# A change to a kernel

A Trainium2 kernel in Tile for eight cores. Each change is traced through the code before it is run; then its result is given, and at the end why.

## The inputs

From the reference program:

~~~python
D_MODEL = 1024
BATCH = 1
SEQ = 1024
DEPTH = 1
GRID_W = 64
CTX_LEN = 256
N_HEADS = 8
HEAD_DIM = 64
V_DIM = 2 * HEAD_DIM
QK_W = N_HEADS * 2 * HEAD_DIM
ATTN_W = N_HEADS * V_DIM
S5_W = 512
S5_GROUP = 16
S5_GROUPS = S5_W // S5_GROUP
S5_STATE = 64
D_FF = 2816
CONV_W = 3
Q_BLOCK = 128
ROPE_THETA = 10000.0
EPS = 1e-6
MIN_NEG_RE = -1e-4
Q_OFF = 0
K_OFF = QK_W
V_OFF = 2 * QK_W
U_OFF = 2 * QK_W + ATTN_W
G_OFF = U_OFF + S5_W
N_IN = G_OFF + 2 * D_MODEL
kernel_name = 'hybrid_s5_diffattn_convffn_block'
_first_inputs = setup_float32
_narrow_inputs = setup_float32
~~~

## The kernel

This version passes the check below. Parts that the changes do not touch are left out, as marked.

~~~python
import math
import numpy as np
import ml_dtypes
import concourse.bass as bass
import concourse.tile as tile
from concourse import mybir
F32 = mybir.dt.float32
BF = mybir.dt.bfloat16
F16 = mybir.dt.float16
I32 = mybir.dt.int32
ORDERED = {mybir.EngineType.PE, mybir.EngineType.Activation, mybir.EngineType.DVE}
AF = mybir.ActivationFunctionType
OP = mybir.AluOpType
AX = mybir.AxisListType
GROUPS = [list(range(8))]
ALL = ("core_a", "core_b", "hbm")
EPS = 1e-6
TWO_PI = 6.2831850
MAGIC = 12582912.0
NRING1 = 8
NTMP = 10
NS5 = 5
DBG = None
def dbg(name, ap):
    if DBG is not None:
        DBG(name, ap)
def input_shard_spec():
    return {
        "c": (None, ALL),
# ... lines 30 to 40 left out
def _tables():
# ... lines 42 to 49 left out
    perm = np.zeros((128, 128), np.float32)
# ... lines 51 to 55 left out
    blk = np.kron(np.eye(2), np.full((64, 64), 1.0 / 64))
    eye = np.eye(128)
    two = np.zeros((128, 128))
# ... lines 59 to 61 left out
    for p in range(32):
        sel[p, p % 2] = 1.0
    cb = np.stack([eye, blk, two, np.ones((128, 128)), sel], 1).astype(ml_dtypes.bfloat16)
    ch = np.stack([eye, perm], 1).astype(np.float16)
    cf = np.zeros((128, 192), np.float32)
    cf[:, 0:9] = np.arange(9)
    cf[:, 9:18] = 8 - np.arange(9)
    cf[:, 18:178] = np.arange(160)
    pc = np.zeros((8, 128, 4), np.float32)
# ... lines 71 to 78 left out
def kernel(tc, ins, outs):
# ... lines 80 to 86 left out
    pid = nc.sync.partition_id()
    ppid = nc.gpsimd.partition_id()
    sy, ac, ve, po, pe = nc.sync, nc.scalar, nc.vector, nc.gpsimd, nc.tensor
    guards = {}
    def opn(key, g):
        guards[key] = g
        return g.__enter__()
    def cls(key):
        guards.pop(key).__exit__(None, None, None)
    P = opn("keep", tc.sbuf_pool(name="keep", bufs=1))
    R1 = opn("ring", tc.sbuf_pool(name="ring", bufs=1))
    T = opn("tmp", tc.sbuf_pool(name="tmp", bufs=1, side="right"))
    M = opn("mid", tc.sbuf_pool(name="mid", bufs=1, side="right"))
    A = opn("pa", tc.sbuf_pool(name="pa", bufs=1, side="right"))
    ring_src = [(R1, NRING1)]
    ring_n = [0]
    def ring():
        ring_n[0] += 1
        return R1.tile([128, 4096], BF, name="ring", tag="ring", bufs=NRING1)
    def ring2():
        return FIN.tile([128, 8192], BF, name="og", tag="og", bufs=2)
    def kt(shape, dt, name):
        return P.tile(shape, dt, name=name)
    def mt(shape, dt, name):
        return M.tile(shape, dt, name=name)
    def at(shape, dt, name):
        return A.tile(shape, dt, name=name)
    def tmp(shape, dt, name):
        n = 1
        for v in shape[1:]:
            n *= v
        size = {F32: 4, BF: 2, F16: 2}[dt]
        t = T.tile([128, 2560 // size], dt, name=name, tag="t25", bufs=NTMP)
        v = t[0:shape[0], 0:n]
        if len(shape) == 3:
            v = v.rearrange("p (a b) -> p a b", a=shape[1])
        elif len(shape) == 4:
            v = v.rearrange("p (a b c) -> p a b c", a=shape[1], b=shape[2])
        return v
    def stmp(shape, dt, name):
        n = 1
        for v in shape[1:]:
            n *= v
        size = {F32: 4, BF: 2, F16: 2}[dt]
        t = T.tile([128, 1280 // size], dt, name=name, tag="s5t", bufs=NS5)
        v = t[0:shape[0], 0:n]
        if len(shape) == 3:
            v = v.rearrange("p (a b) -> p a b", a=shape[1])
        elif len(shape) == 4:
            v = v.rearrange("p (a b c) -> p a b c", a=shape[1], b=shape[2])
        return v
    def pool_ps(name):
        return opn("psum", tc.psum_pool(name=name, bufs=1, reuse_waits="tile"))
    def gather(dst, src, pattern):
        with tc.collective(replica_groups=GROUPS, shared_outs=[dst], sems=1) as cc:
            (recv,) = cc.sems
            cc.remote_dma_broadcast_einops(dst, src, remote_sem=recv, repeat=pattern)
            cc.wait_inc(recv, 16, acquire=[dst])
    def alltoall(dst, src, pattern="R P S F -> S P R F"):
        with tc.collective(replica_groups=GROUPS, shared_outs=[dst], sems=1) as cc:
            (recv,) = cc.sems
            cc.remote_dma_broadcast_einops(dst, src, remote_sem=recv, rearrange=pattern)
            cc.wait_inc(recv, 16, acquire=[dst])
    PSP = pool_ps("ps0")
    def pst(shape, dt, tag, bufs):
        return PSP.tile(shape, dt, name=tag, tag=tag, bufs=bufs)
# ... lines 153 to 155 left out
    sy.dma_start(out=ccol[:, 0:1], in_=ins["c"][:, :].rearrange("o c -> c o"))
    sy.dma_start(out=ccol[:, 1:2], in_=ins["c_ctx"][:].unsqueeze(1))
    ada1 = ring()
    for i in range(2):
        sy.dma_start(out=ada1[:, i * 1024:(i + 1) * 1024], in_=ins["ada_w"][0, :, i * 1024:(i + 1) * 1024])
    cb = kt([128, 5, 128], BF, "cb")
    ch = kt([128, 2, 128], F16, "ch")
    cf = kt([128, 192], F32, "cf")
    idb, blk, two, ones, sel = [cb[:, i] for i in range(5)]
    idh, perm = ch[:, 0], ch[:, 1]
    ac.dma_start(out=ch[:], in_=ch_d[:, :, :])
    ac.dma_start(out=cb[:], in_=cb_d[:, :, :])
    xs = {}
    def xload(t):
        if t >= 10:
            return
        xs[t] = tmp([128, 1024], BF, "xs")
        src = ins["ctx"][0, t * 128:(t + 1) * 128, :] if t < 2 else ins["x"][0, (t - 2) * 128:(t - 1) * 128, :]
        sy.dma_start(out=xs[t], in_=src)
# ... lines 175 to 177 left out
    sy.dma_start(out=packA[0:48, :], in_=ins["ada_b"][0].rearrange("(a b) -> a b", b=128))
    sy.dma_start(out=packA[48:56, :], in_=ins["norm1_w"][0].rearrange("(a b) -> a b", b=128))
    sy.dma_start(out=packA[56:57, :].rearrange("o (u p) -> o u p", u=2), in_=ins["q_norm_w"][:, :].unsqueeze(1).to_broadcast([1, 2, 64]))
    sy.dma_start(out=packA[57:58, :].rearrange("o (u p) -> o u p", u=2), in_=ins["k_norm_w"][:, :].unsqueeze(1).to_broadcast([1, 2, 64]))
    for t in range(4, 7):
        xload(t)
    s5r = at([4, 2, 128], BF, "s5r")
    po.dma_start(out=s5r[:, 0, :], in_=ins["s5_a_re"][0].rearrange("d (r g) p -> (d r) (g p)", g=2))
    po.dma_start(out=s5r[:, 1, :], in_=ins["s5_a_im"][0].rearrange("d (r g) p -> (d r) (g p)", g=2))
    sdt = at([4, 2], BF, "sdt")
    po.dma_start(out=sdt[:], in_=ins["s5_log_dt"][0].rearrange("d (r g) -> (d r) g", g=2))
    po.dma_start(out=cf[:], in_=cf_d[:, :])
# ... lines 190 to 193 left out
    epst = kt([128, 2], F32, "epst")
    ve.memset(epst[:, 0:1], EPS)
    ve.memset(epst[:, 1:2], 64 * EPS)
    def rsqrt(dst, src, scratch):
        ve.tensor_scalar(out=dst.bitcast(I32), in0=src.bitcast(I32), scalar1=1, scalar2=None, op0=OP.logical_shift_right)
        ve.tensor_scalar(out=dst.bitcast(I32), in0=dst.bitcast(I32), scalar1=-1, scalar2=0x5F3759DF, op0=OP.mult, op1=OP.add)
        for _ in range(2):
            ve.tensor_tensor(out=scratch, in0=dst, in1=dst, op=OP.mult)
            ve.scalar_tensor_tensor(out=scratch, in0=scratch, scalar=-0.5, in1=src, op0=OP.mult, op1=OP.mult)
            ve.scalar_tensor_tensor(out=dst, in0=scratch, scalar=1.5, in1=dst, op0=OP.add, op1=OP.mult)
    hT = at([128, 8, 1280], F16, "hT")
# ... lines 205 to 216 left out
    adab, n1, qnw, knw = pcol[:, 0:48], pcol[:, 48:56], pcol[:, 56:57], pcol[:, 57:58]
    def stat(i):
        a, b = 2 * i, 2 * i + 1
        ac.activation(out=junkA[:], in_=xs[a], func=AF.Square, accum_out=ssq[:, a:a + 1])
        ve.scalar_tensor_tensor(out=junkV[:], in0=xs[b], scalar=1.0, in1=xs[b], op0=OP.mult, op1=OP.mult, accum_out=ssq[:, b:b + 1])
        ac.activation(out=rs[:, a:b + 1], in_=ssq[:, a:b + 1], func=AF.Sqrt, scale=1.0 / 1024, bias=epst[:, 0:1])
    def trans(i):
        a, b = 2 * i, 2 * i + 1
        ve.reciprocal(out=rs[:, a:b + 1], in_=rs[:, a:b + 1])
        tps = []
        for t in (a, b):
            xn = tmp([128, 1024], F16, "xn")
            xload(t + 7)
            ve.tensor_scalar(out=xn, in0=xs[t], scalar1=rs[:, t:t + 1], scalar2=None, op0=OP.mult)
            tp = pst([128, 8, 128], F16, "t1", 3)
            for k in range(8):
                pe.transpose(out=tp[:, k], in_=xn[:, k * 128:(k + 1) * 128], identity=idh)
            tps.append(tp)
        ac.copy(out=hT[:, :, a * 128:(a + 1) * 128], in_=tps[0][:])
        ve.tensor_copy(out=hT[:, :, b * 128:(b + 1) * 128], in_=tps[1][:])
    def modulate(c0, n, acts):
        ci = 1 if c0 == 0 else 0
        for k in range(8):
            if k in acts:
                ac.activation(out=hT[:, k, c0:c0 + n], in_=hT[:, k, c0:c0 + n], func=AF.Identity, scale=mm1[:, k, ci:ci + 1], bias=m1[:, 0, k, ci:ci + 1])
            else:
                ve.tensor_scalar(out=hT[:, k, c0:c0 + n], in0=hT[:, k, c0:c0 + n], scalar1=mm1[:, k, ci:ci + 1],
                                 scalar2=m1[:, 0, k, ci:ci + 1], op0=OP.mult, op1=OP.add)
    with tc.manual_schedule(engines=ORDERED):
        ac.activation(out=cs[:, 0], in_=epst[:], func=AF.Tanh)
        ac.activation(out=cs[:, 0], in_=ccol[:], func=AF.Tanh, scale=0.5)
        ve.tensor_scalar(out=cs[:, 1], in0=cs[:, 0], scalar1=0.5, scalar2=0.5, op0=OP.mult, op1=OP.add)
        ve.tensor_tensor(out=sil[:], in0=cs[:, 1], in1=ccol[:], op=OP.mult)
# ... lines 250 to 259 left out
        stat(1)
        trans(0)
        stat(2)
        trans(1)
        ps = pst([128, 128], BF, "t1", 3)
        pe.transpose(out=ps[:, 0:58], in_=packA[:], identity=idb[0:58, 0:58])
        ve.tensor_copy(out=pcol[:], in_=ps[:, 0:58])
        stat(3)
        trans(2)
        ps = pst([128, 16, 2], F32, "mm", 4)
        for k in range(16):
            pe.matmul(ps[:, k, :], lhsT=mall1[:, k * 128:(k + 1) * 128], rhs=sel[0:16, 0:2], start=True, stop=True)
        ve.tensor_tensor(out=m1[:], in0=ps[:].rearrange("p (s k) c -> p s k c", s=2),
                         in1=adab[:, 0:16].rearrange("p (s k) -> p s k", s=2).unsqueeze(3).to_broadcast([128, 2, 8, 2]), op=OP.add)
        ve.scalar_tensor_tensor(out=mm1[:], in0=m1[:, 1], scalar=1.0, in1=n1.unsqueeze(2).to_broadcast([128, 8, 2]), op0=OP.add, op1=OP.mult)
        modulate(0, 256, (7,))
        stat(4)
        trans(3)
        modulate(256, 512, (5, 7))
        trans(4)
        modulate(768, 512, (5, 7))
    rq_w = at([128, 2, 128], F16, "rq_w")
    po.tensor_scalar(out=rq_w[:, 0], in0=perm, scalar1=qnw, scalar2=None, op0=OP.mult)
    po.tensor_scalar(out=rq_w[:, 1], in0=perm, scalar1=knw, scalar2=None, op0=OP.mult)
    wz = at([128, 8, 448], BF, "wz")
    def wslice(c0, n):
        return ins["w_in"][0, :, bass.ds(c0 + pid * n, n)].rearrange("(k p) n -> p k n", p=128)
    sy.dma_start(out=wz[:, :, 384:448], in_=wslice(3072, 64))
    sy.dma_start(out=wz[:, :, 128:256], in_=wslice(1024, 128))
    sy.dma_start(out=wz[:, :, 0:128], in_=wslice(0, 128))
    sy.dma_start(out=wz[:, :, 256:384], in_=wslice(2048, 128))
    rope = at([128, 2, 1024], F32, "rope")
    sy.dma_start(out=rope[:], in_=rope_d[:, :, :])
    lamr = at([1, 256], BF, "lamr")
    for i, n in enumerate(("lam_q1", "lam_k1", "lam_q2", "lam_k2")):
        sy.dma_start(out=lamr[:, i * 64:(i + 1) * 64], in_=ins[n][:, :])
# ... lines 296 to 300 left out
    sy.dma_start(out=drow[:], in_=ins["s5_d"][:, :])
    pack = at([57, 128], BF, "pack")
    sy.dma_start(out=pack[0:8, :], in_=ins["norm2_w"][0].rearrange("(a b) -> a b", b=128))
    sy.dma_start(out=pack[8:12, :], in_=ins["glu_b"][0].rearrange("(a b) -> a b", b=128))
    sy.dma_start(out=pack[12:56, :], in_=ins["conv_b"][0].rearrange("(a b) -> a b", b=128))
    sy.dma_start(out=pack[56:57, :], in_=ins["subln_w"][:, :])
    pack2 = at([88, 128], BF, "pack2")
    sy.dma_start(out=pack2[:], in_=ins["conv_w"][0, 0:2].rearrange("j (a b) -> (j a) b", b=128))
    pack3 = at([44, 128], BF, "pack3")
    sy.dma_start(out=pack3[:], in_=ins["conv_w"][0, 2].rearrange("(a b) -> a b", b=128))
    rows = kt([1, 2048], BF, "rows")
    sy.dma_start(out=rows[0:1, :], in_=ins["b_gate"][:, :])
    ada2 = ring()
    sy.dma_start(out=ada2[:], in_=ins["ada_w"][0, :, 2048:6144])
    hown = kt([128, 8, 128], F16, "hown")
    po.tensor_copy(out=hown[:], in_=hT[:, :, bass.ds(256 + ppid * 128, 128)])
    dbg("hT", hT[:])
    qz = mt([128, 2, 1024], F16, "qz")
    po.memset(qz[64:128, 0, :], 0.0)
    po.memset(qz[0:64, 1, :], 0.0)
    kT = mt([128, 1280], F16, "kT")
    vt = mt([128, 10, 128], BF, "vt")
    rqs = mt([128, 8, 2], F32, "rqs")
# ... lines 324 to 326 left out
    for t in range(8):
        for k in range(8):
            pe.matmul(ups[0:32, t, :], lhsT=hT[:, k, t:256:8], rhs=wz[:, k, 384:448], start=(k == 0), stop=(k == 7))
    ac.copy(out=utc[:], in_=ups[0:32].rearrange("p t (g c) -> p g t c", g=4))
    def qk(isq, t0, n):
        w0 = 0 if isq else 128
        nw = qnw if isq else knw
        z = pst([128, 512], F32, "mm", 4)
        for k in range(8):
            pe.matmul(z[:, 0:n], lhsT=wz[:, k, w0:w0 + 128], rhs=hT[:, k, t0:t0 + n], start=(k == 0), stop=(k == 7))
        z16 = tmp([128, 512], F16, "z16")
        ac.copy(out=z16[:, 0:n], in_=z[:, 0:n])
        sq = tmp([128, 512], BF, "sq")
        ac.activation(out=sq[:, 0:n], in_=z[:, 0:n], func=AF.Square)
        if isq:
            for j in range(4):
                pe.matmul(psv[:, (t0 - 256) // 128 + j, :], lhsT=sq[:, j * 128:(j + 1) * 128], rhs=two[:, 0:2], start=True, stop=True)
        else:
            var = pst([128, 512], F32, "mm", 4)
            pe.matmul(var[:, 0:n], lhsT=blk, rhs=sq[:, 0:n], start=True, stop=True)
            rst = tmp([128, 512], F32, "rst")
            ac.activation(out=rst[:, 0:n], in_=var[:, 0:n], func=AF.Sqrt, bias=epst[:, 0:1])
            ve.reciprocal(out=rst[:, 0:n], in_=rst[:, 0:n])
        if t0 == 0:
            ve.scalar_tensor_tensor(out=kT[:, 0:n], in0=z16[:, 0:n], scalar=nw, in1=rst[:, 0:n], op0=OP.mult, op1=OP.mult)
            return
        rot = pst([128, 512], F32, "mm", 4)
        pe.matmul(rot[:], lhsT=rq_w[:, 0 if isq else 1], rhs=z16, start=True, stop=True)
        ta = tmp([128, 512], F32, "ta")
        tb = tmp([128, 512], F32, "tb")
        r0 = t0 - 256
        ve.scalar_tensor_tensor(out=ta, in0=z16, scalar=nw, in1=rope[:, 0, r0:r0 + 512], op0=OP.mult, op1=OP.mult)
        ve.tensor_tensor(out=tb, in0=rot[:], in1=rope[:, 1, r0:r0 + 512], op=OP.mult)
        if isq:
            for m in range(2):
                h = slice(64 * m, 64 * m + 64)
                po.tensor_tensor(out=qz[h, m, r0:r0 + 512], in0=ta[h], in1=tb[h], op=OP.add)
        else:
            ve.tensor_tensor(out=ta, in0=ta, in1=tb, op=OP.add)
            ve.tensor_tensor(out=kT[:, t0:t0 + 512], in0=ta, in1=rst, op=OP.mult)
    qk(False, 0, 256)
    qk(False, 256, 512)
    psv = pst([128, 8, 2], F32, "sv", 1)
    qk(True, 256, 512)
    qk(False, 768, 512)
    for g0 in (0, 4, 8):
        g1 = min(g0 + 4, 10)
        ps = pst([128, 4, 128], F32, "mm", 4)
        for t in range(g0, g1):
            for k in range(8):
                pe.matmul(ps[:, t - g0, :], lhsT=hT[:, k, t * 128:(t + 1) * 128], rhs=wz[:, k, 256:384], start=(k == 0), stop=(k == 7))
        ac.copy(out=vt[:, g0:g1, :], in_=ps[:, 0:g1 - g0, :])
    qk(True, 768, 512)
    ac.activation(out=rqs[:], in_=psv[:], func=AF.Sqrt, bias=epst[:, 1:2], scale=64.0)
    ve.reciprocal(out=rqs[:], in_=rqs[:])
    ups = pst([128, 8, 64], F32, "mm", 4)
    for t in range(8):
        for k in range(8):
            pe.matmul(ups[:, t, :], lhsT=hT[:, k, 256 + t:1280:8], rhs=wz[:, k, 384:448], start=(k == 0), stop=(k == 7))
    ac.copy(out=utm[:], in_=ups[:].rearrange("p t (g c) -> p g t c", g=4))
# ... lines 387 to 391 left out
        ps = pst([128, 512], F32, "mm", 4)
        pe.matmul(ps[0:1, :], lhsT=sil[:, 0:1], rhs=ada2[:, n * 512:(n + 1) * 512], start=True, stop=True)
        (ac.copy if n % 2 else ve.tensor_copy)(out=mrow2[0:1, n * 512:(n + 1) * 512], in_=ps[0:1, :])
    sy.dma_start(out=mall2[8:9, :], in_=ins["ada_b"][:, 2048:6144])
    gather(mall2[0:8, :], mrow2[0:1, :], "R p f -> S (R p) f")
    pcs = kt([128, 4], F32, "pcs")
    sy.dma_start(out=pcs[:], in_=pc_d[bass.ds(pid, 1), :, :].rearrange("o p f -> (o p) f"))
    xown = kt([128, 1024], BF, "xown")
    sy.dma_start(out=xown[:], in_=ins["x"][0, bass.ds(pid * 128, 128), :])
    wglu = kt([128, 4, 512], BF, "wglu")
    sy.dma_start(out=wglu[:], in_=ins["glu_w"][0].rearrange("(k p) n -> p k n", p=128))
    def rload(src, a):
        t = ring()[:].rearrange("p (a b) -> p a b", a=a)
        sy.dma_start(out=t, in_=src)
        return t
# ... lines 407 to 420 left out
        sy.dma_start(out=t[:, 0:n], in_=ins["w_down"][0, j * 512:j * 512 + n * 128, :].rearrange("(k p) n -> p k n", p=128))
        wds.append(t)
    ps = pst([128, 512], F32, "mm", 4)
    pe.matmul(ps[:, 0:256], lhsT=ones[0:1, :], rhs=lamr[:], start=True, stop=True)
    lamb = at([128, 4, 64], F32, "lamb")
    ac.copy(out=lamb[:], in_=ps[:, 0:256])
    po.tensor_tensor(out=lamb[:, 0], in0=lamb[:, 0], in1=lamb[:, 1], op=OP.mult)
    po.tensor_tensor(out=lamb[:, 2], in0=lamb[:, 2], in1=lamb[:, 3], op=OP.mult)
    lamt = at([128, 4], F32, "lamt")
    ve.tensor_reduce(out=lamt[:, 0:1], in_=lamb[:, 0], axis=AX.X, op=OP.add)
    ve.tensor_reduce(out=lamt[:, 1:2], in_=lamb[:, 2], axis=AX.X, op=OP.add)
    ac.activation(out=lamt[:, 2:4], in_=lamt[:, 0:2], func=AF.Exp)
    nlam = kt([128, 1], F32, "nlam")
    ve.scalar_tensor_tensor(out=nlam[:], in0=lamt[:, 3:4], scalar=-0.2, in1=lamt[:, 2:3], op0=OP.add, op1=OP.subtract)
    ps = pst([128, 16], BF, "t1", 3)
    dtr = at([4, 128], BF, "dtr")
    ve.tensor_copy(out=dtr[:].rearrange("a (g p) -> a g p", g=2), in_=sdt[:].unsqueeze(2).to_broadcast([4, 2, 64]))
    pe.transpose(out=ps[:, 0:4], in_=s5r[:, 0, :], identity=idb[0:4, 0:4])
    pe.transpose(out=ps[:, 4:8], in_=s5r[:, 1, :], identity=idb[0:4, 0:4])
    pe.transpose(out=ps[:, 8:12], in_=dtr[:], identity=idb[0:4, 0:4])
    sp = at([128, 8, 4], F32, "sp")
    re, im, dt, red, imy, den, t0_, t1_ = [sp[:, i] for i in range(8)]
    ve.tensor_scalar(out=re, in0=ps[:, 0:4], scalar1=-1e-4, scalar2=None, op0=OP.min)
    ve.tensor_copy(out=im, in_=ps[:, 4:8])
    ac.activation(out=dt, in_=ps[:, 8:12], func=AF.Exp)
    po.tensor_tensor(out=red, in0=re, in1=dt, op=OP.mult)
    po.tensor_tensor(out=imy, in0=im, in1=dt, op=OP.mult)
    po.tensor_scalar(out=imy, in0=imy, scalar1=1.0 / (2 * math.pi), scalar2=None, op0=OP.mult)
    po.tensor_tensor(out=den, in0=re, in1=re, op=OP.mult)
    po.tensor_tensor(out=t0_, in0=im, in1=im, op=OP.mult)
    po.tensor_tensor(out=den, in0=den, in1=t0_, op=OP.add)
    ve.reciprocal(out=den, in_=den)
    pw = at([128, 4, 4, 9], F32, "pw")
    mag, ysn, ycs, yr = pw[:, 0], pw[:, 1], pw[:, 2], pw[:, 3]
    for d in range(2):
        nt = cf[:, 9 * d:9 * d + 9].unsqueeze(1).to_broadcast([128, 2, 9])
        po.tensor_tensor(out=mag[:, 2 * d:2 * d + 2], in0=red[:, 2 * d:2 * d + 2].unsqueeze(2).to_broadcast([128, 2, 9]), in1=nt, op=OP.mult)
        po.tensor_tensor(out=ysn[:, 2 * d:2 * d + 2], in0=imy[:, 2 * d:2 * d + 2].unsqueeze(2).to_broadcast([128, 2, 9]), in1=nt, op=OP.mult)
    def reduce_turns(eng, dst, scr):
        eng.tensor_scalar(out=scr, in0=dst, scalar1=MAGIC, scalar2=-MAGIC, op0=OP.add, op1=OP.add)
        eng.tensor_tensor(out=dst, in0=dst, in1=scr, op=OP.subtract)
    reduce_turns(po, ysn, yr)
    po.tensor_scalar(out=ycs, in0=ysn, scalar1=0.25, scalar2=None, op0=OP.add)
    reduce_turns(po, ycs, yr)
    ph = at([128, 4], F32, "ph")
    po.tensor_copy(out=ph[:, 0:2], in_=ysn[:, 0:2, 8])
    po.tensor_copy(out=ph[:, 2:4], in_=ysn[:, 2:4, 0])
# ... lines 468 to 470 left out
    po.tensor_tensor(out=tsn, in0=ph[:].unsqueeze(2).to_broadcast([128, 4, 160]),
                     in1=cf[:, 18:178].unsqueeze(1).to_broadcast([128, 4, 160]), op=OP.mult)
    reduce_turns(po, tsn, ttm[:])
    po.tensor_scalar(out=tcs, in0=tsn, scalar1=0.25, scalar2=None, op0=OP.add)
    reduce_turns(po, tcs, ttm[:])
    ac.activation(out=pw[:, 1:3], in_=pw[:, 1:3], func=AF.Sin, scale=TWO_PI)
    ac.activation(out=tr[:], in_=tr[:], func=AF.Sin, scale=TWO_PI)
    ac.activation(out=mag, in_=mag, func=AF.Exp)
    ap_ = at([128, 2, 4, 9], F32, "ap_")
    po.tensor_tensor(out=ap_[:, 0], in0=mag, in1=ycs, op=OP.mult)
    po.tensor_tensor(out=ap_[:, 1], in0=mag, in1=ysn, op=OP.mult)
    rho = mt([128, 4], F32, "rho")
    po.tensor_copy(out=rho[:, 0:2], in_=mag[:, 0:2, 8])
    po.tensor_copy(out=rho[:, 2:4], in_=mag[:, 2:4, 0])
    a1 = at([128, 6, 4], F32, "a1")
    arm, ai, cr, ci_, tA, tB = [a1[:, i] for i in range(6)]
    po.tensor_scalar(out=arm[:, 0:2], in0=ap_[:, 0, 0:2, 1], scalar1=-1.0, scalar2=None, op0=OP.add)
    po.tensor_scalar(out=arm[:, 2:4], in0=ap_[:, 0, 2:4, 7], scalar1=-1.0, scalar2=None, op0=OP.add)
    po.tensor_copy(out=ai[:, 0:2], in_=ap_[:, 1, 0:2, 1])
    po.tensor_copy(out=ai[:, 2:4], in_=ap_[:, 1, 2:4, 7])
    po.tensor_tensor(out=tA, in0=arm, in1=re, op=OP.mult)
    po.tensor_tensor(out=tB, in0=ai, in1=im, op=OP.mult)
    po.tensor_tensor(out=tA, in0=tA, in1=tB, op=OP.add)
    po.tensor_tensor(out=cr, in0=tA, in1=den, op=OP.mult)
    po.tensor_tensor(out=tA, in0=ai, in1=re, op=OP.mult)
    po.tensor_tensor(out=tB, in0=arm, in1=im, op=OP.mult)
    po.tensor_tensor(out=tA, in0=tA, in1=tB, op=OP.subtract)
# ... lines 498 to 523 left out
    CA = mt([128, 2, 4, 9, 16], BF, "CA")
    for d in range(2):
# ... lines 526 to 531 left out
        X = stmp([128, 4, 128], BF, "X").rearrange("p (r i) f -> p r i f", i=2)
# ... lines 533 to 586 left out
    pe.transpose(out=ps[:, 0:57], in_=pack[:], identity=idb[0:57, 0:57])
    ac.copy(out=pcol2[:], in_=ps[:, 0:57])
    n2, glub, convb, sublnw = pcol2[:, 0:8], pcol2[:, 8:12], pcol2[:, 12:56], pcol2[:, 56:57]
    hglub = kt([128, 4], F32, "hglub")
    po.tensor_scalar(out=hglub[:], in0=glub, scalar1=0.5, scalar2=None, op0=OP.mult)
    cw = kt([128, 3, 44], F32, "cw")
    for i, (src, n) in enumerate(((pack2, 88), (pack3, 44))):
        ps = pst([128, 128], BF, "t1", 3)
# ... lines 595 to 598 left out
    L = opn("late", tc.sbuf_pool(name="late", bufs=1, side="right", reuse_waits="tile"))
    def lt(shape, dt, name):
        return L.tile(shape, dt, name=name)
    PSP = pool_ps("ps1")
    St = lt([128, 2, 4, 160], BF, "St")
    def s5_scan(dp):
        d, pr = dp // 2, dp % 2
        ps = pst([128, 2, 160], F32, "w", 2)
        for g2 in range(2):
            gl = 2 * pr + g2
            rhs = Ug[:, gl, 0:160] if d == 0 else Ug[:, gl, 191:31:-1]
            for i in range(2):
                pe.matmul(ps[g2 * 64:(g2 + 1) * 64, i, :], lhsT=Mi[:, dp, i, g2 * 64:(g2 + 1) * 64], rhs=rhs, start=True, stop=True)
        csb = tcs[:, dp].unsqueeze(1).to_broadcast([128, 2, 160])
        snb = tsn[:, dp].unsqueeze(1).to_broadcast([128, 2, 160])
        e0 = stmp([128, 2, 160], F32, "e0")
        e1 = stmp([128, 2, 160], F32, "e1")
        f = stmp([128, 2, 160], F32, "f")
        ve.tensor_tensor(out=e0, in0=ps[:], in1=csb, op=OP.mult)
        ve.tensor_tensor(out=e1, in0=ps[:], in1=snb, op=OP.mult)
        po.tensor_tensor(out=e0[:, 0], in0=e0[:, 0], in1=e1[:, 1], op=OP.add)
        po.tensor_tensor(out=e0[:, 1], in0=e0[:, 1], in1=e1[:, 0], op=OP.subtract)
        for i in range(2):
            ve.tensor_tensor_scan(out=f[:, i], data0=rho[:, dp:dp + 1].to_broadcast([128, 160]), data1=e0[:, i],
                                  initial=0.0, op0=OP.mult, op1=OP.add)
        g0 = stmp([128, 2, 160], F32, "g0")
        g1 = stmp([128, 2, 160], F32, "g1")
        po.tensor_tensor(out=g0, in0=f, in1=csb, op=OP.mult)
        po.tensor_tensor(out=g1, in0=f, in1=snb, op=OP.mult)
        so = St[:, :, dp, :] if d == 0 else St[:, :, dp, ::-1]
        po.tensor_tensor(out=so[:, 0], in0=g0[:, 0], in1=g1[:, 1], op=OP.subtract)
        po.tensor_tensor(out=so[:, 1], in0=g0[:, 1], in1=g1[:, 0], op=OP.add)
    ysb = lt([128, 512], BF, "ysb")
    hRt = lt([16, 8, 512], BF, "hRt")
    def s5_out():
        yh = tmp([128, 512], F32, "yh")
        for g2 in range(2):
            yps = pst([128, 2, 128], F32, "w", 2)
            h = slice(g2 * 64, g2 * 64 + 64)
            for pr in range(2):
                gl = 2 * pr + g2
                pe.matmul(yps[:, pr, :], lhsT=Ug[:, gl, 32:160], rhs=Tz[:, gl, :], start=True, stop=False)
                for q in range(4):
                    d, i = q // 2, q % 2
                    dp = 2 * d + pr
                    lhs = St[h, i, dp, 31:159] if d == 0 else St[h, i, dp, 1:129]
                    m0 = 1 if d == 0 else 0
                    pe.matmul(yps[:, pr, :], lhsT=lhs, rhs=CA[h, i, dp, m0:m0 + 8, :].rearrange("p m c -> p (m c)"), start=False, stop=(q == 3))
            ac.activation(out=yh.rearrange("p (r g f) -> p r g f", r=2, g=2)[:, :, g2, :], in_=yps[:], func=AF.Copy, scale=0.5)
        y3 = tmp([128, 512], F32, "y3")
        po.tensor_tensor(out=y3, in0=yh, in1=yh, op=OP.mult)
        po.tensor_scalar(out=y3, in0=y3, scalar1=4 * 0.044715, scalar2=1.0, op0=OP.mult, op1=OP.add)
        po.tensor_tensor(out=y3, in0=y3, in1=yh, op=OP.mult)
        ac.activation(out=y3, in_=y3, func=AF.Tanh, scale=2 * 0.7978845608028654)
        ve.scalar_tensor_tensor(out=ysb[:], in0=y3, scalar=1.0, in1=yh, op0=OP.add, op1=OP.mult)
        dbg("ysb", ysb[:])
        alltoall(hRt[:], ysb[:], "R (S a) f -> S a R f")
    sg = lt([128, 2048], BF, "sg")
    def gates(n):
        ps = pst([128, 512], F32, "w", 2)
        pe.matmul(ps[:], lhsT=ones[0:1, :], rhs=rows[0:1, n * 512:(n + 1) * 512], start=True, stop=False)
        for k in range(8):
            pe.matmul(ps[:], lhsT=hown[:, k, :], rhs=wgs[n][:, k, :], start=False, stop=(k == 7))
        ac.activation(out=sg[:, n * 512:(n + 1) * 512], in_=ps[:], func=AF.Tanh, scale=0.5)
    oall = lt([128, 8, 128], F32, "oall")
    oss = lt([128, 3, 8], F32, "oss")
    oT2 = lt([64, 8, 2, 128], BF, "oT2")
    junkO = lt([128, 128], BF, "junkO")
    for t in range(8):
        pms = []
        for m in range(2):
            S = pst([128, 1536], F32, "S", 2)
            for c0, n in ((0, 512), (512, 512), (1024, 256)):
                pe.matmul(S[:, c0:c0 + n], lhsT=qz[:, m, t * 128:(t + 1) * 128], rhs=kT[:, c0:c0 + n], start=True, stop=True)
            st = T.tile([128, 4], F32, name="st", tag="st", bufs=8)
            ve.tensor_reduce(out=st[:, 0:1], in_=S[:, 0:1280], axis=AX.X, op=OP.max, negate=True)
            rq = rqs[:, t, m:m + 1]
            ve.tensor_scalar(out=st[:, 1:2], in0=st[:, 0:1], scalar1=rq, scalar2=None, op0=OP.mult)
            pm = tmp([128, 1280], F16, "pm")
            ac.activation(out=pm, in_=S[:, 0:1280], func=AF.Exp, scale=rq, bias=st[:, 1:2], accum_out=st[:, 2:3])
            ve.reciprocal(out=st[:, 3:4], in_=st[:, 2:3])
            dg = T.tile([128, 128], F16, name="dg", tag="dg", bufs=4)
            if m == 0:
                ve.tensor_scalar(out=dg[:], in0=idh, scalar1=st[:, 3:4], scalar2=None, op0=OP.mult)
            else:
                ve.tensor_scalar(out=dg[:], in0=idh, scalar1=st[:, 3:4], scalar2=nlam[:], op0=OP.mult, op1=OP.mult)
            pms.append((pm, dg))
        aT = tmp([128, 10, 128], BF, "aT")
        for g0 in (0, 4, 8):
            g1 = min(g0 + 4, 10)
            ap4 = pst([128, 4, 128], F32, "w", 2)
            for g in range(g0, g1):
                for m in range(2):
                    pe.matmul(ap4[:, g - g0, :], lhsT=pms[m][0][:, g * 128:(g + 1) * 128], rhs=pms[m][1][:], start=(m == 0), stop=(m == 1))
            if g0 == 0:
                ve.tensor_copy(out=aT[:, g0:g1], in_=ap4[:, 0:g1 - g0])
            else:
                ac.copy(out=aT[:, g0:g1], in_=ap4[:, 0:g1 - g0])
        op_ = pst([128, 128], F32, "w", 2)
        for g in range(10):
            pe.matmul(op_[:], lhsT=aT[:, g, :], rhs=vt[:, g, :], start=(g == 0), stop=(g == 9))
        ve.tensor_copy(out=oall[:, t], in_=op_[:])
        if t < 4:
            gates(t)
        if t in (1, 2):
            s5_scan(2 * t - 2)
            s5_scan(2 * t - 1)
        if t == 5:
            s5_out()
        ac.activation(out=junkO[:], in_=op_[:], func=AF.Square, accum_out=oss[:, 0, t:t + 1])
        if t in (3, 6, 7):
            b0 = {3: 0, 6: 4, 7: 7}[t]
            bs = slice(b0, t + 1)
            ve.tensor_scalar(out=oss[:, 0, bs], in0=oss[:, 0, bs], scalar1=1.0 / (128 * 0.64), scalar2=EPS / 0.64, op0=OP.mult, op1=OP.add)
            rsqrt(oss[:, 1, bs], oss[:, 0, bs], oss[:, 2, bs])
            for j in range(b0, t + 1):
                on = tmp([128, 128], BF, "on")
                ve.tensor_scalar(out=on, in0=oall[:, j], scalar1=oss[:, 1, j:j + 1], scalar2=None, op0=OP.mult)
                ps = pst([128, 128], BF, "w", 2)
                pe.transpose(out=ps[:], in_=on, identity=idb)
                for hh in range(2):
                    h = slice(64 * hh, 64 * hh + 64)
                    ve.tensor_scalar(out=oT2[:, j, hh, :], in0=ps[h], scalar1=sublnw[h], scalar2=None, op0=OP.mult)
    dbg("oT2", oT2[:])
    oR2 = lt([64, 8, 2, 128], BF, "oR2")
    alltoall(oR2[:].rearrange("p r h f -> p r (h f)"), oT2[:].rearrange("p r h f -> p r (h f)"))
    cls("psum")
    PSP = pool_ps("ps2")
    gab = kt([128, 2, 1024], F32, "gab")
    for i, c0 in ((0, 0), (1, 3072)):
        for n in range(2):
# ... lines 730 to 760 left out
    for n in range(2):
# ... lines 762 to 766 left out
        ve.scalar_tensor_tensor(out=ta, in0=sg[:, sl], scalar=1.0, in1=p1[:], op0=OP.add, op1=OP.mult)
        tas.append(ta)
    oR = lt([128, 8, 128], BF, "oR")
    ve.tensor_copy(out=oR[0:64], in_=oR2[:, :, 0, :])
    ac.copy(out=oR[64:128, 0:4], in_=oR2[:, 0:4, 1, :])
    ve.tensor_copy(out=oR[64:128, 4:8], in_=oR2[:, 4:8, 1, :])
    mgT = lt([128, 8, 128], BF, "mgT")
    for n in range(2):
        sl = slice(n * 512, n * 512 + 512)
# ... lines 776 to 838 left out
    PSP = pool_ps("ps3")
    cls("late")
    cls("mid")
    FIN = opn("fin", tc.sbuf_pool(name="fin", bufs=1, side="right", reuse_waits="tile"))
    actT = FIN.tile([128, 22, 128], BF, name="actT")
# ... lines 844 to 880 left out
~~~

## The check

Each version is built for the chip and then run in the instruction-level simulator with its race detector on. The run must end, and the outputs must be finite and agree with the reference within bounds. A version can fail by a data race, a semaphore race, a deadlock, NaN or inf, wrong values, a read of memory that it has not written, or a refusal by the build. The simulator fills memory that was never written with NaN and refuses most reads of bytes that still belong to an earlier tile. Tile gives a tile its slot at its first write; tiles of one tag take their slots in the order in which the code first writes them, while other ready work may be reordered; a deadlock over slots is found when the kernel is built.

## Change 1, to the kernel above

~~~diff
--- before.py
+++ after.py
@@ -62,7 +62,11 @@
     for p in range(32):
         sel[p, p % 2] = 1.0
     cb = np.stack([eye, blk, two, np.ones((128, 128)), sel], 1).astype(ml_dtypes.bfloat16)
-    ch = np.stack([eye, perm], 1).astype(np.float16)
+    ksel = np.zeros((128, 6, 128))
+    for t in range(6):
+        for m in range(2):
+            ksel[t * 4 + m * 2:t * 4 + m * 2 + 2, t, m * 64:(m + 1) * 64] = 1.0
+    ch = np.concatenate([np.stack([eye, perm], 1), ksel], 1).astype(np.float16)
     cf = np.zeros((128, 192), np.float32)
     cf[:, 0:9] = np.arange(9)
     cf[:, 9:18] = 8 - np.arange(9)
@@ -159,10 +163,10 @@
     for i in range(2):
         sy.dma_start(out=ada1[:, i * 1024:(i + 1) * 1024], in_=ins["ada_w"][0, :, i * 1024:(i + 1) * 1024])
     cb = kt([128, 5, 128], BF, "cb")
-    ch = kt([128, 2, 128], F16, "ch")
+    ch = kt([128, 8, 128], F16, "ch")
     cf = kt([128, 192], F32, "cf")
     idb, blk, two, ones, sel = [cb[:, i] for i in range(5)]
-    idh, perm = ch[:, 0], ch[:, 1]
+    idh, perm, ksel = ch[:, 0], ch[:, 1], ch[:, 2:8]
     ac.dma_start(out=ch[:], in_=ch_d[:, :, :])
     ac.dma_start(out=cb[:], in_=cb_d[:, :, :])
     xs = {}
@@ -181,6 +185,11 @@
     sy.dma_start(out=packA[57:58, :].rearrange("o (u p) -> o u p", u=2), in_=ins["k_norm_w"][:, :].unsqueeze(1).to_broadcast([1, 2, 64]))
     for t in range(4, 7):
         xload(t)
+    wz = at([128, 8, 448], BF, "wz")
+    def wslice(c0, n):
+        return ins["w_in"][0, :, bass.ds(c0 + pid * n, n)].rearrange("(k p) n -> p k n", p=128)
+    sy.dma_start(out=wz[:, :, 384:448], in_=wslice(3072, 64))
+    sy.dma_start(out=wz[:, :, 128:256], in_=wslice(1024, 128))
     s5r = at([4, 2, 128], BF, "s5r")
     po.dma_start(out=s5r[:, 0, :], in_=ins["s5_a_re"][0].rearrange("d (r g) p -> (d r) (g p)", g=2))
     po.dma_start(out=s5r[:, 1, :], in_=ins["s5_a_im"][0].rearrange("d (r g) p -> (d r) (g p)", g=2))
@@ -220,20 +229,21 @@
         ac.activation(out=junkA[:], in_=xs[a], func=AF.Square, accum_out=ssq[:, a:a + 1])
         ve.scalar_tensor_tensor(out=junkV[:], in0=xs[b], scalar=1.0, in1=xs[b], op0=OP.mult, op1=OP.mult, accum_out=ssq[:, b:b + 1])
         ac.activation(out=rs[:, a:b + 1], in_=ssq[:, a:b + 1], func=AF.Sqrt, scale=1.0 / 1024, bias=epst[:, 0:1])
+    tps = {}
     def trans(i):
         a, b = 2 * i, 2 * i + 1
         ve.reciprocal(out=rs[:, a:b + 1], in_=rs[:, a:b + 1])
-        tps = []
         for t in (a, b):
             xn = tmp([128, 1024], F16, "xn")
             xload(t + 7)
             ve.tensor_scalar(out=xn, in0=xs[t], scalar1=rs[:, t:t + 1], scalar2=None, op0=OP.mult)
-            tp = pst([128, 8, 128], F16, "t1", 3)
+            tps[t] = pst([128, 8, 128], F16, "t1", 4)
             for k in range(8):
-                pe.transpose(out=tp[:, k], in_=xn[:, k * 128:(k + 1) * 128], identity=idh)
-            tps.append(tp)
-        ac.copy(out=hT[:, :, a * 128:(a + 1) * 128], in_=tps[0][:])
-        ve.tensor_copy(out=hT[:, :, b * 128:(b + 1) * 128], in_=tps[1][:])
+                pe.transpose(out=tps[t][:, k], in_=xn[:, k * 128:(k + 1) * 128], identity=idh)
+    def evac(i, second=None):
+        a, b = 2 * i, 2 * i + 1
+        ac.copy(out=hT[:, :, a * 128:(a + 1) * 128], in_=tps[a][:])
+        (second or ve.tensor_copy)(out=hT[:, :, b * 128:(b + 1) * 128], in_=tps[b][:])
     def modulate(c0, n, acts):
         ci = 1 if c0 == 0 else 0
         for k in range(8):
@@ -260,32 +270,32 @@
         stat(1)
         trans(0)
         stat(2)
-        trans(1)
-        ps = pst([128, 128], BF, "t1", 3)
+        ps = pst([128, 128], BF, "mm", 4)
         pe.transpose(out=ps[:, 0:58], in_=packA[:], identity=idb[0:58, 0:58])
         ve.tensor_copy(out=pcol[:], in_=ps[:, 0:58])
+        evac(0)
+        trans(1)
         stat(3)
-        trans(2)
+        evac(1)
         ps = pst([128, 16, 2], F32, "mm", 4)
         for k in range(16):
             pe.matmul(ps[:, k, :], lhsT=mall1[:, k * 128:(k + 1) * 128], rhs=sel[0:16, 0:2], start=True, stop=True)
         ve.tensor_tensor(out=m1[:], in0=ps[:].rearrange("p (s k) c -> p s k c", s=2),
                          in1=adab[:, 0:16].rearrange("p (s k) -> p s k", s=2).unsqueeze(3).to_broadcast([128, 2, 8, 2]), op=OP.add)
         ve.scalar_tensor_tensor(out=mm1[:], in0=m1[:, 1], scalar=1.0, in1=n1.unsqueeze(2).to_broadcast([128, 8, 2]), op0=OP.add, op1=OP.mult)
-        modulate(0, 256, (7,))
+        trans(2)
+        modulate(0, 256, (5, 7))
         stat(4)
+        evac(2, ac.copy)
         trans(3)
         modulate(256, 512, (5, 7))
+        evac(3)
         trans(4)
+        evac(4)
         modulate(768, 512, (5, 7))
     rq_w = at([128, 2, 128], F16, "rq_w")
     po.tensor_scalar(out=rq_w[:, 0], in0=perm, scalar1=qnw, scalar2=None, op0=OP.mult)
     po.tensor_scalar(out=rq_w[:, 1], in0=perm, scalar1=knw, scalar2=None, op0=OP.mult)
-    wz = at([128, 8, 448], BF, "wz")
-    def wslice(c0, n):
-        return ins["w_in"][0, :, bass.ds(c0 + pid * n, n)].rearrange("(k p) n -> p k n", p=128)
-    sy.dma_start(out=wz[:, :, 384:448], in_=wslice(3072, 64))
-    sy.dma_start(out=wz[:, :, 128:256], in_=wslice(1024, 128))
     sy.dma_start(out=wz[:, :, 0:128], in_=wslice(0, 128))
     sy.dma_start(out=wz[:, :, 256:384], in_=wslice(2048, 128))
     rope = at([128, 2, 1024], F32, "rope")
@@ -328,6 +338,9 @@
         for k in range(8):
             pe.matmul(ups[0:32, t, :], lhsT=hT[:, k, t:256:8], rhs=wz[:, k, 384:448], start=(k == 0), stop=(k == 7))
     ac.copy(out=utc[:], in_=ups[0:32].rearrange("p t (g c) -> p g t c", g=4))
+    kst = at([128, 3, 10, 2], F32, "kst")
+    krow = at([128, 10, 2, 2], F16, "krow")
+    kbc = at([24, 2, 128], F16, "kbc")
     def qk(isq, t0, n):
         w0 = 0 if isq else 128
         nw = qnw if isq else knw
@@ -338,18 +351,11 @@
         ac.copy(out=z16[:, 0:n], in_=z[:, 0:n])
         sq = tmp([128, 512], BF, "sq")
         ac.activation(out=sq[:, 0:n], in_=z[:, 0:n], func=AF.Square)
-        if isq:
-            for j in range(4):
-                pe.matmul(psv[:, (t0 - 256) // 128 + j, :], lhsT=sq[:, j * 128:(j + 1) * 128], rhs=two[:, 0:2], start=True, stop=True)
-        else:
-            var = pst([128, 512], F32, "mm", 4)
-            pe.matmul(var[:, 0:n], lhsT=blk, rhs=sq[:, 0:n], start=True, stop=True)
-            rst = tmp([128, 512], F32, "rst")
-            ac.activation(out=rst[:, 0:n], in_=var[:, 0:n], func=AF.Sqrt, bias=epst[:, 0:1])
-            ve.reciprocal(out=rst[:, 0:n], in_=rst[:, 0:n])
+        for j in range(n // 128):
+            dst = psv[:, (t0 - 256) // 128 + j, :] if isq else psk[:, t0 // 128 + j, :]
+            pe.matmul(dst, lhsT=sq[:, j * 128:(j + 1) * 128], rhs=two[:, 0:2], start=True, stop=True)
         if t0 == 0:
-            ve.scalar_tensor_tensor(out=kT[:, 0:n], in0=z16[:, 0:n], scalar=nw, in1=rst[:, 0:n], op0=OP.mult, op1=OP.mult)
-            return
+            return z16
         rot = pst([128, 512], F32, "mm", 4)
         pe.matmul(rot[:], lhsT=rq_w[:, 0 if isq else 1], rhs=z16, start=True, stop=True)
         ta = tmp([128, 512], F32, "ta")
@@ -363,12 +369,36 @@
                 po.tensor_tensor(out=qz[h, m, r0:r0 + 512], in0=ta[h], in1=tb[h], op=OP.add)
         else:
             ve.tensor_tensor(out=ta, in0=ta, in1=tb, op=OP.add)
-            ve.tensor_tensor(out=kT[:, t0:t0 + 512], in0=ta, in1=rst, op=OP.mult)
-    qk(False, 0, 256)
-    qk(False, 256, 512)
-    psv = pst([128, 8, 2], F32, "sv", 1)
+        return ta
+    def knorm(b, t0, t1):
+        n = t1 - t0
+        ac.activation(out=kst[:, 0, t0:t1], in_=psk[:, t0:t1, :], func=AF.Sqrt, bias=epst[:, 0:1])
+        ve.reciprocal(out=kst[:, 1, t0:t1], in_=kst[:, 0, t0:t1])
+        ve.tensor_copy(out=krow[:, t0:t1, :, 0], in_=kst[:, 1, t0:t1])
+        ve.tensor_tensor(out=krow[:, t0:t1, :, 1], in0=kst[:, 1, t0:t1], in1=krow[:, t0:t1, :, 0], op=OP.subtract)
+        ps = pst([128, 128], F16, "t1", 3)
+        pe.transpose(out=ps[0:4 * n, :], in_=krow[:, t0:t1].rearrange("p t m i -> p (t m i)"), identity=idh)
+        ac.copy(out=kbc[0:4 * n, b, :], in_=ps[0:4 * n, :])
+    def kbcast(b, t, first, cnt):
+        ps = pst([128, 512], F32, "mm", 4)
+        n = 24 if b == 0 else 16
+        for j in range(cnt):
+            pe.matmul(ps[:, j * 128:(j + 1) * 128], lhsT=ksel[0:n, t - first + j, :], rhs=kbc[0:n, b, :], start=True, stop=True)
+        return ps
+    psk = pst([128, 18, 2], F32, "sv", 1)
+    psv = psk[:, 10:18]
+    kc_ = qk(False, 0, 256)
+    k1_ = qk(False, 256, 512)
+    knorm(0, 0, 6)
     qk(True, 256, 512)
-    qk(False, 768, 512)
+    ps = kbcast(0, 0, 0, 2)
+    ve.scalar_tensor_tensor(out=kT[:, 0:256], in0=kc_[:, 0:256], scalar=knw, in1=ps[:, 0:256], op0=OP.mult, op1=OP.mult)
+    ps = kbcast(0, 2, 0, 4)
+    ve.tensor_tensor(out=kT[:, 256:768], in0=k1_, in1=ps[:], op=OP.mult)
+    k2_ = qk(False, 768, 512)
+    knorm(1, 6, 10)
+    ps = kbcast(1, 6, 6, 4)
+    ve.tensor_tensor(out=kT[:, 768:1280], in0=k2_, in1=ps[:], op=OP.mult)
     for g0 in (0, 4, 8):
         g1 = min(g0 + 4, 10)
         ps = pst([128, 4, 128], F32, "mm", 4)
@@ -377,7 +407,7 @@
                 pe.matmul(ps[:, t - g0, :], lhsT=hT[:, k, t * 128:(t + 1) * 128], rhs=wz[:, k, 256:384], start=(k == 0), stop=(k == 7))
         ac.copy(out=vt[:, g0:g1, :], in_=ps[:, 0:g1 - g0, :])
     qk(True, 768, 512)
-    ac.activation(out=rqs[:], in_=psv[:], func=AF.Sqrt, bias=epst[:, 1:2], scale=64.0)
+    ac.activation(out=rqs[:], in_=psv, func=AF.Sqrt, bias=epst[:, 1:2], scale=64.0)
     ve.reciprocal(out=rqs[:], in_=rqs[:])
     ups = pst([128, 8, 64], F32, "mm", 4)
     for t in range(8):
@@ -434,14 +464,14 @@
     ve.scalar_tensor_tensor(out=nlam[:], in0=lamt[:, 3:4], scalar=-0.2, in1=lamt[:, 2:3], op0=OP.add, op1=OP.subtract)
     ps = pst([128, 16], BF, "t1", 3)
     dtr = at([4, 128], BF, "dtr")
-    ve.tensor_copy(out=dtr[:].rearrange("a (g p) -> a g p", g=2), in_=sdt[:].unsqueeze(2).to_broadcast([4, 2, 64]))
+    po.tensor_copy(out=dtr[:].rearrange("a (g p) -> a g p", g=2), in_=sdt[:].unsqueeze(2).to_broadcast([4, 2, 64]))
     pe.transpose(out=ps[:, 0:4], in_=s5r[:, 0, :], identity=idb[0:4, 0:4])
     pe.transpose(out=ps[:, 4:8], in_=s5r[:, 1, :], identity=idb[0:4, 0:4])
     pe.transpose(out=ps[:, 8:12], in_=dtr[:], identity=idb[0:4, 0:4])
     sp = at([128, 8, 4], F32, "sp")
     re, im, dt, red, imy, den, t0_, t1_ = [sp[:, i] for i in range(8)]
-    ve.tensor_scalar(out=re, in0=ps[:, 0:4], scalar1=-1e-4, scalar2=None, op0=OP.min)
-    ve.tensor_copy(out=im, in_=ps[:, 4:8])
+    ac.copy(out=sp[:, 0:2].rearrange("p a b -> p (a b)"), in_=ps[:, 0:8])
+    po.tensor_scalar(out=re, in0=re, scalar1=-1e-4, scalar2=None, op0=OP.min)
     ac.activation(out=dt, in_=ps[:, 8:12], func=AF.Exp)
     po.tensor_tensor(out=red, in0=re, in1=dt, op=OP.mult)
     po.tensor_tensor(out=imy, in0=im, in1=dt, op=OP.mult)
@@ -587,6 +617,9 @@
     pe.transpose(out=ps[:, 0:57], in_=pack[:], identity=idb[0:57, 0:57])
     ac.copy(out=pcol2[:], in_=ps[:, 0:57])
     n2, glub, convb, sublnw = pcol2[:, 0:8], pcol2[:, 8:12], pcol2[:, 12:56], pcol2[:, 56:57]
+    subT = kt([64, 2], F32, "subT")
+    po.tensor_copy(out=subT[:, 0:1], in_=sublnw[0:64])
+    ac.copy(out=subT[:, 1:2], in_=sublnw[64:128])
     hglub = kt([128, 4], F32, "hglub")
     po.tensor_scalar(out=hglub[:], in0=glub, scalar1=0.5, scalar2=None, op0=OP.mult)
     cw = kt([128, 3, 44], F32, "cw")
@@ -664,64 +697,100 @@
     oss = lt([128, 3, 8], F32, "oss")
     oT2 = lt([64, 8, 2, 128], BF, "oT2")
     junkO = lt([128, 128], BF, "junkO")
-    for t in range(8):
-        pms = []
-        for m in range(2):
-            S = pst([128, 1536], F32, "S", 2)
-            for c0, n in ((0, 512), (512, 512), (1024, 256)):
-                pe.matmul(S[:, c0:c0 + n], lhsT=qz[:, m, t * 128:(t + 1) * 128], rhs=kT[:, c0:c0 + n], start=True, stop=True)
-            st = T.tile([128, 4], F32, name="st", tag="st", bufs=8)
-            ve.tensor_reduce(out=st[:, 0:1], in_=S[:, 0:1280], axis=AX.X, op=OP.max, negate=True)
-            rq = rqs[:, t, m:m + 1]
-            ve.tensor_scalar(out=st[:, 1:2], in0=st[:, 0:1], scalar1=rq, scalar2=None, op0=OP.mult)
-            pm = tmp([128, 1280], F16, "pm")
-            ac.activation(out=pm, in_=S[:, 0:1280], func=AF.Exp, scale=rq, bias=st[:, 1:2], accum_out=st[:, 2:3])
-            ve.reciprocal(out=st[:, 3:4], in_=st[:, 2:3])
-            dg = T.tile([128, 128], F16, name="dg", tag="dg", bufs=4)
+    Ss, sts, pms, dgs, aTs, aps, ops_ = {}, {}, {}, {}, {}, {}, {}
+    def a_score(t, m):
+        S = Ss[t, m] = pst([128, 1536], F32, "S", 2)
+        for c0, n in ((0, 512), (512, 512), (1024, 256)):
+            pe.matmul(S[:, c0:c0 + n], lhsT=qz[:, m, t * 128:(t + 1) * 128], rhs=kT[:, c0:c0 + n], start=True, stop=True)
+    def a_max(t, m):
+        st = sts[t, m] = T.tile([128, 4], F32, name="st", tag="st", bufs=8)
+        ve.tensor_reduce(out=st[:, 0:1], in_=Ss[t, m][:, 0:1280], axis=AX.X, op=OP.max, negate=True)
+        ve.tensor_scalar(out=st[:, 1:2], in0=st[:, 0:1], scalar1=rqs[:, t, m:m + 1], scalar2=None, op0=OP.mult)
+    def a_exp(t, m):
+        st = sts[t, m]
+        pms[t, m] = tmp([128, 1280], F16, "pm")
+        ac.activation(out=pms[t, m], in_=Ss[t, m][:, 0:1280], func=AF.Exp, scale=rqs[:, t, m:m + 1], bias=st[:, 1:2], accum_out=st[:, 2:3])
+    def a_diag(t, m):
+        st = sts[t, m]
+        ve.reciprocal(out=st[:, 3:4], in_=st[:, 2:3])
+        dg = dgs[t, m] = T.tile([128, 128], F16, name="dg", tag="dg", bufs=4)
+        with tc.high_priority():
             if m == 0:
-                ve.tensor_scalar(out=dg[:], in0=idh, scalar1=st[:, 3:4], scalar2=None, op0=OP.mult)
+                po.tensor_scalar(out=dg[:], in0=idh, scalar1=st[:, 3:4], scalar2=None, op0=OP.mult)
             else:
-                ve.tensor_scalar(out=dg[:], in0=idh, scalar1=st[:, 3:4], scalar2=nlam[:], op0=OP.mult, op1=OP.mult)
-            pms.append((pm, dg))
-        aT = tmp([128, 10, 128], BF, "aT")
-        for g0 in (0, 4, 8):
-            g1 = min(g0 + 4, 10)
-            ap4 = pst([128, 4, 128], F32, "w", 2)
-            for g in range(g0, g1):
-                for m in range(2):
-                    pe.matmul(ap4[:, g - g0, :], lhsT=pms[m][0][:, g * 128:(g + 1) * 128], rhs=pms[m][1][:], start=(m == 0), stop=(m == 1))
-            if g0 == 0:
-                ve.tensor_copy(out=aT[:, g0:g1], in_=ap4[:, 0:g1 - g0])
-            else:
-                ac.copy(out=aT[:, g0:g1], in_=ap4[:, 0:g1 - g0])
-        op_ = pst([128, 128], F32, "w", 2)
+                po.tensor_scalar(out=dg[:], in0=idh, scalar1=st[:, 3:4], scalar2=nlam[:], op0=OP.mult, op1=OP.mult)
+    def a_mix(t, gi):
+        g0, g1 = ((0, 4), (4, 8), (8, 10))[gi]
+        if gi == 0:
+            aTs[t] = tmp([128, 10, 128], BF, "aT")
+        ap4 = aps[t, gi] = pst([128, 4, 128], F32, "w", 2)
+        for g in range(g0, g1):
+            for m in range(2):
+                pe.matmul(ap4[:, g - g0, :], lhsT=pms[t, m][:, g * 128:(g + 1) * 128], rhs=dgs[t, m][:], start=(m == 0), stop=(m == 1))
+    def a_mixe(t, gi, cp):
+        g0, g1 = ((0, 4), (4, 8), (8, 10))[gi]
+        cp(out=aTs[t][:, g0:g1], in_=aps[t, gi][:, 0:g1 - g0])
+    def a_out(t):
+        op_ = ops_[t] = pst([128, 128], F32, "w", 2)
         for g in range(10):
-            pe.matmul(op_[:], lhsT=aT[:, g, :], rhs=vt[:, g, :], start=(g == 0), stop=(g == 9))
-        ve.tensor_copy(out=oall[:, t], in_=op_[:])
-        if t < 4:
-            gates(t)
-        if t in (1, 2):
-            s5_scan(2 * t - 2)
-            s5_scan(2 * t - 1)
-        if t == 5:
-            s5_out()
-        ac.activation(out=junkO[:], in_=op_[:], func=AF.Square, accum_out=oss[:, 0, t:t + 1])
-        if t in (3, 6, 7):
-            b0 = {3: 0, 6: 4, 7: 7}[t]
-            bs = slice(b0, t + 1)
-            ve.tensor_scalar(out=oss[:, 0, bs], in0=oss[:, 0, bs], scalar1=1.0 / (128 * 0.64), scalar2=EPS / 0.64, op0=OP.mult, op1=OP.add)
-            rsqrt(oss[:, 1, bs], oss[:, 0, bs], oss[:, 2, bs])
-            for j in range(b0, t + 1):
-                on = tmp([128, 128], BF, "on")
-                ve.tensor_scalar(out=on, in0=oall[:, j], scalar1=oss[:, 1, j:j + 1], scalar2=None, op0=OP.mult)
-                ps = pst([128, 128], BF, "w", 2)
-                pe.transpose(out=ps[:], in_=on, identity=idb)
-                for hh in range(2):
-                    h = slice(64 * hh, 64 * hh + 64)
-                    ve.tensor_scalar(out=oT2[:, j, hh, :], in0=ps[h], scalar1=sublnw[h], scalar2=None, op0=OP.mult)
+            pe.matmul(op_[:], lhsT=aTs[t][:, g, :], rhs=vt[:, g, :], start=(g == 0), stop=(g == 9))
+    def a_oute(t):
+        ac.copy(out=oall[:, t], in_=ops_[t][:])
+        ac.activation(out=junkO[:], in_=ops_[t][:], func=AF.Square, accum_out=oss[:, 0, t:t + 1])
+    def a_norm(b0, b1):
+        bs = slice(b0, b1)
+        ve.tensor_scalar(out=oss[:, 0, bs], in0=oss[:, 0, bs], scalar1=1.0 / (128 * 0.64), scalar2=EPS / 0.64, op0=OP.mult, op1=OP.add)
+        rsqrt(oss[:, 1, bs], oss[:, 0, bs], oss[:, 2, bs])
+    def a_fin(t, pool=True):
+        on = stmp([128, 128], BF, "on")
+        (po if pool else ve).tensor_scalar(out=on, in0=oall[:, t], scalar1=oss[:, 1, t:t + 1], scalar2=None, op0=OP.mult)
+        ps = pst([128, 128], BF, "w", 2)
+        pe.transpose(out=ps[:], in_=on, identity=idb)
+        for hh in range(2):
+            h = slice(64 * hh, 64 * hh + 64)
+            (ve.tensor_copy if hh == 0 else ac.copy)(out=oT2[:, t, hh, :], in_=ps[h])
+    with tc.manual_schedule(engines=ORDERED):
+        for i in range(9):
+            p = i - 1
+            if i < 8:
+                a_score(i, 0)
+                a_max(i, 0)
+                a_exp(i, 0)
+            if p >= 0:
+                a_diag(p, 1)
+            if i < 8:
+                a_score(i, 1)
+                a_max(i, 1)
+            if p >= 0:
+                if i in (2, 3, 4, 5):
+                    s5_scan(i - 2)
+                a_mix(p, 0)
+                a_mixe(p, 0, ve.tensor_copy)
+                a_mix(p, 1)
+                a_mixe(p, 1, ac.copy)
+            if i < 8:
+                a_exp(i, 1)
+                a_diag(i, 0)
+            if p >= 0:
+                a_mix(p, 2)
+                a_mixe(p, 2, ac.copy)
+                a_out(p)
+                a_oute(p)
+            if i == 7:
+                s5_out()
+            if i in (5, 8):
+                b0, b1 = {5: (0, 4), 8: (4, 8)}[i]
+                a_norm(b0, b1)
+            if i in (6, 7):
+                a_fin(2 * i - 12)
+                a_fin(2 * i - 11)
+        for t in range(4, 8):
+            a_fin(t, t % 2 == 0)
     dbg("oT2", oT2[:])
     oR2 = lt([64, 8, 2, 128], BF, "oR2")
     alltoall(oR2[:].rearrange("p r h f -> p r (h f)"), oT2[:].rearrange("p r h f -> p r (h f)"))
+    for n in range(4):
+        gates(n)
     cls("psum")
     PSP = pool_ps("ps2")
     gab = kt([128, 2, 1024], F32, "gab")
@@ -767,9 +836,9 @@
         ve.scalar_tensor_tensor(out=ta, in0=sg[:, sl], scalar=1.0, in1=p1[:], op0=OP.add, op1=OP.mult)
         tas.append(ta)
     oR = lt([128, 8, 128], BF, "oR")
-    ve.tensor_copy(out=oR[0:64], in_=oR2[:, :, 0, :])
-    ac.copy(out=oR[64:128, 0:4], in_=oR2[:, 0:4, 1, :])
-    ve.tensor_copy(out=oR[64:128, 4:8], in_=oR2[:, 4:8, 1, :])
+    for hh in range(2):
+        h = slice(64 * hh, 64 * hh + 64)
+        ve.tensor_scalar(out=oR[h], in0=oR2[:, :, hh, :], scalar1=subT[:, hh:hh + 1], scalar2=None, op0=OP.mult)
     mgT = lt([128, 8, 128], BF, "mgT")
     for n in range(2):
         sl = slice(n * 512, n * 512 + 512)
~~~

### Trace

1. Hunks in order.
- `_tables`: adds `ksel` [128,6,128]; `ch` becomes [128,8,128] F16.
- Load: `ch` tile grows; `ksel = ch[:, 2:8]`.
- `wz` and two of its loads move earlier in pool A.
- `trans` is split from `evac`; tag `t1` is asked with bufs 4 there.
- Norm phase: the packA transpose moves to tag `mm`; evacuations are reordered.
- `kst`, `krow`, `kbc` are new; the `blk` variance matmul goes; `psk` [128,18,2] F32 takes tag `sv`, with `psv` a slice of it.
- `knorm` (tag `t1`, bufs 3) and `kbcast` (tag `mm`, bufs 4) are added; the kT writes change.
- The s5 parameter copies change engine.
- `subT` is new, applied at `oR` instead of `oT2`.
- The attention loop becomes a manual pipeline on `S`, `w`, `t25`, `st`, `dg`, `s5t`; `gates` move after the all-to-all.

2. Table indices. Is the row order of `krow` that of `ksel`? `"p t m i -> p (t m i)"` puts (t,m,i) on row 4t+2m+i. `ksel[t*4+m*2 : +2, t, m*64:(m+1)*64]` selects both i rows. First, t=0,m=0: rows 0,1 to columns 0..63. Last, t=5,m=1: rows 22,23 to columns 64..127. Batch 0 has 6 tiles, 24 rows; batch 1 has 4 tiles, 16 rows, with `t - first + j` = 0..3. The contraction sums high and low parts, so each head's reciprocal root reaches its 64 partitions. The rows agree.

3. Is the scale of `psk` right? `rqs` takes `scale=64.0` with bias 64*EPS on the same `two` product, so that product is consistent with a mean over 64 giving the extra 1/8. The `two` fill is left out; its passing use for `psv` implies 1/64. Then Sqrt with bias EPS is the K norm. The low part is `kst - krow` before rounding to F16, so precision holds. `knorm` transposes F16 to F16, and its 4n output rows at partition 0 are all written. Each `kbc[0:n]` read is covered.

4. Do the K temporaries survive in `t25` (10 slots)? From `kc_`, counting first writes: z16 0, sq 1; second call z16 2, sq 3, ta 4, tb 5; the Q call 6, 7, 8, 9. The kT writes that read `kc_` and `k1_` come before the third K call in the code. No slot waits on a later reader.

5. `psk` bank. Matmuls into `psv` share the bank with the ACT read in `knorm`. Each matmul is a complete group, and the Trainium skill's PSUM page says that `first_mm` clears bits, not data, so finished columns remain. The tracking of one tensor's bank orders PE against ACT. No lost sum here.

6. Norm phase order. trans(0) writes two tiles; evac(0) precedes trans(1); evac(1) precedes trans(2); evac(2), evac(3), evac(4) follow likewise. At most two tiles are live unevacuated at code position, so tag order alone makes no cycle. stat(3) needs xs6, xs7: `xload(0+7)` runs in trans(0). stat(4) needs xs8 (t=1) and xs9 (t=2), both loaded. `m1` is computed after `pcol` and before modulate(0). modulate(256,512) reads tiles 2..5, evacuated by evac(1) and evac(2). modulate(768,512) follows evac(3) and evac(4).

7. PSUM tags of `ps0`. Before: `t1` 3, `mm` 4, `sv` 1, each tile one bank: [128,8,128] F16 is 2048 bytes, [128,512] F32 is 2048 bytes, and `sv` is padded to one. Sum 8 banks, exactly the 16 KiB. After: `pst([128, 8, 128], F16, "t1", 4)` in `trans`, while `knorm` and the s5 parameter transpose still ask 3. Does another pool open between trans and qk? The printed names go from `ps0` to `ps1`, and `ps1` opens after `cw`; `knorm` and `sv` thus stand in `ps0`.

8. Can `t1` then fit? A tag shares its slots among all its tiles. With 4 slots the pool needs 4 + 4 + 1 = 9 banks, 18432 bytes against 16384. `mm` is used at 4 in the norm phase and afterwards. Moving packA to `mm` frees a turn in `t1` but no bank. If the builder instead demands one bufs value for a tag, 4 against 3 is itself refused. Only a builder that takes the smaller or later count escapes. The finding is a space or consistency refusal.

9. Attention pipeline. `S` 2 slots: score(i,0) needs exp(i-1,0), and score(i,1) needs exp(i-1,1), both earlier in ACT order. At i=0 both are free; at i=4 the S of (3,1) was read by exp(3,1) at the end of trip 3; at i=8 no score is issued. `w` 2 slots: mix(p,0), mix(p,1), mix(p,2), out(p), each with its evacuation listed before the next but one. `dg` 4: diag(p,1) and diag(i,0) alternate, freed by mix(p,2). `dg` is written by GpSimd from SBUF operands, which is legal. `st` 8 covers four trips. s5_scan(0..3) runs at i=2..5, s5_out at i=7 after all scans.

10. Norm and finish. a_norm(0,4) at i=5 needs oute(3), issued at i=4. a_fin(0..3) come at i=6,7. a_norm(4,8) at i=8 follows oute(7); a_fin(4..7) follow. All eight `oT2` blocks are written before the all-to-all.

11. `subT`. `sublnw[64:128]` goes to partitions 0..63 through ACT. At `oR[h]` both input and scalar start at partition 0 and output at 0 or 64. The factor is per value dimension, so it commutes with the exchange. The value is unchanged. `gates` still run before `sg` is read. The s5 copy `ac.copy(out=sp[:, 0:2]...)` reads PSUM on ACT, and the GpSimd ops after it read SBUF only.

12. Weighing. Arithmetic, slots and orders close. The ninth PSUM bank in step 8 would be met at build time, on every schedule, before any simulation. The remaining doubt is how the builder resolves two counts for one tag. The forecast is a refusal by the build.

Verdict before the run: the build refuses it (chance of passing: 32 in 100).

### Result

The version was refused by the build.

~~~text
AssertionError: In a pool, same tags must have the same bufs, align_bytes and offset, but bufs 3 != 4 or align_bytes 32 != 32 or offset None != None for t1
~~~

## Trying a fix

Steps 7 and 8 found it. In the message, 3 is the count asked by the other printed `t1` tiles, 4 that of `tps[t]` in `trans`; alignment and offset agree. Step 6's two live tiles need no fourth slot, and 4 everywhere would need nine PSUM banks.

~~~diff
--- before.py
+++ after.py
@@ -238,5 +238,5 @@
             xload(t + 7)
             ve.tensor_scalar(out=xn, in0=xs[t], scalar1=rs[:, t:t + 1], scalar2=None, op0=OP.mult)
-            tps[t] = pst([128, 8, 128], F16, "t1", 4)
+            tps[t] = pst([128, 8, 128], F16, "t1", 3)
             for k in range(8):
                 pe.transpose(out=tps[t][:, k], in_=xn[:, k * 128:(k + 1) * 128], identity=idh)
~~~

All printed `t1` requests then agree at 3, and 3 + 4 + 1 banks fill PSUM exactly. Each `evac(i)` stands before `trans(i + 1)`, so the ordered engines free slots in time and the deferred evacuations stay. What remains open is what the refusal hid: SBUF room for the larger `ch` and the new K tiles, the ordered attention pipeline, and `tc.high_priority` within it. These weigh moderately against a pass. Chance of passing: 77 in 100.

The patched version passed the check.

The run confirms that equal counts for `t1` remove the refusal, and that no fault stood hidden behind it for the check; the patched version was not run on a chip. The patch cures the fault and gives up only the fourth `t1` slot, so less transposing may run ahead of the evacuations. Raising every `t1` request to 4 would also need one bank fewer elsewhere, for example one `mm` slot fewer; that was not tried.

## Why change 1 failed

The rule that decides the case comes from the build's own assertion: in a pool, tiles of one tag must have the same `bufs`, `align_bytes` and `offset`. Before the change every printed `t1` request in `ps0`, the one in `trans` included, asked for 3, which kept these lines legal. The build stopped at this consistency check, so a refusal for space was never reached.

On a chip. The build refuses this version, so no program exists and nothing reaches a chip.

The trace in hindsight. Step 8 decided it: "If the builder instead demands one bufs value for a tag, 4 against 3 is itself refused" is the real cause, but offered as an alternative. Step 12 then put "The ninth PSUM bank in step 8" first; the message names unequal counts, and no space refusal was run.

Step 9 is incomplete in "`w` 2 slots: mix(p,0), mix(p,1), mix(p,2), out(p)": the scans also take two-slot `w` tiles, as do `s5_out` and `a_fin`.

Step 3 infers the `two` fill, a left-out line. The patched version keeps the pipeline, `krow` and `psk` parts and passes, which settles them for the check.

To carry over. When a change alters the `bufs`, `align_bytes` or `offset` of a tagged tile, compare every other request for that tag in the same pool, helpers added by the change included; unequal values are refused at build. Sum the banks separately.
